# A change to a kernel

A Trainium2 kernel in raw Bass. Each change is traced through the code before it is run; then its result is given, and at the end why.

## The inputs

From the reference program:

~~~python
D_MODEL = 1024
BATCH = 1
SEQ = 1024
DEPTH = 1
CHUNK = 64
Q_BLOCK = 128
SPARSE_Q_BLOCK = 64
D_MIX = D_MODEL
A_HEADS = 4
A_QK_DIM = 64
A_V_DIM = 2 * A_QK_DIM
A_WIDTH = A_HEADS * A_V_DIM
A_QK_WIDTH = A_HEADS * 2 * A_QK_DIM
B_HEADS = 8
B_HEAD_DIM = 64
B_WIDTH = B_HEADS * B_HEAD_DIM
IDX_HEADS = 4
IDX_DIM = 64
TOPK_MAX = 256
N_BUCKETS = 32
MAX_DISTANCE = 128
N_BIAS_HEADS = A_HEADS + B_HEADS
EPS = 1e-6
SPLIT_SIZES = (A_QK_WIDTH, A_QK_WIDTH, A_WIDTH, A_WIDTH,
               B_WIDTH, B_WIDTH, B_WIDTH, B_WIDTH,
               IDX_HEADS * IDX_DIM, IDX_DIM, IDX_HEADS)
D_IN_PROJ = sum(SPLIT_SIZES)
kernel_name = "hybrid_diffattn_dsa_streaming_block"
_drawn_inputs = setup_inputs
def setup_inputs(seed: int = 0) -> dict:
    key = jax.random.key(seed)
    ks = jax.random.split(key, 12)
    f32 = jnp.float32
    x = jax.random.normal(ks[0], (BATCH, SEQ, D_MODEL), f32)
    norm_w = 1.0 + 0.01 * jax.random.normal(ks[1], (DEPTH, D_MODEL), f32)
    w_in = jax.random.normal(ks[2], (DEPTH, D_MODEL, D_IN_PROJ), f32) * D_MODEL ** -0.5
    w_out = jax.random.normal(ks[3], (DEPTH, D_MIX, D_MODEL), f32) * D_MIX ** -0.5
    lambda_q1 = 0.1 * jax.random.normal(ks[4], (DEPTH, A_QK_DIM), f32)
    lambda_k1 = 0.1 * jax.random.normal(ks[5], (DEPTH, A_QK_DIM), f32)
    lambda_q2 = 0.1 * jax.random.normal(ks[6], (DEPTH, A_QK_DIM), f32)
    lambda_k2 = 0.1 * jax.random.normal(ks[7], (DEPTH, A_QK_DIM), f32)
    subln_w = 1.0 + 0.01 * jax.random.normal(ks[8], (DEPTH, A_V_DIM), f32)
    rel_bias = 0.5 * jax.random.normal(ks[9], (N_BUCKETS, N_BIAS_HEADS), f32)
    final_norm_w = 1.0 + 0.01 * jax.random.normal(ks[10], (D_MODEL,), f32)
    return {"x": x, "norm_w": norm_w, "w_in": w_in, "w_out": w_out,
            "lambda_q1": lambda_q1, "lambda_k1": lambda_k1,
            "lambda_q2": lambda_q2, "lambda_k2": lambda_k2,
            "subln_w": subln_w, "rel_bias": rel_bias, "final_norm_w": final_norm_w}
def setup_inputs(seed=0):
    import zlib
    import numpy as np
    out = dict(_drawn_inputs(seed))
    spreads = {}
    factors = {'norm_w': 6.452,
     'lambda_k1': 5.597,
     'lambda_q2': 5.953,
     'subln_w': 8.0,
     'final_norm_w': 5.843}
    for name, (base, spread) in spreads.items():
        noise = np.random.default_rng([zlib.crc32(name.encode()), seed]).standard_normal(out[name].shape)
        drawn = base * np.exp(spread * noise) if base else spread * noise
        out[name] = __import__('jax').numpy.asarray(drawn.astype(out[name].dtype))
    for name, factor in factors.items():
        out[name] = (out[name] * factor).astype(out[name].dtype)
    return out
~~~

## The kernel

This version passes the check below. Parts that the changes do not touch are left out, as marked.

~~~python
import math
import concourse.bass as bass
import numpy as np
from concourse import mybir
SEQ, D_MODEL = 1024, 1024
P = 128
CHUNK = 64
TILES = SEQ // P
DB = D_MODEL // P
WIDTH = 512
HALF = 512
HEAD = 64
# ... lines 13 to 51 left out
def build(nc, x, norm_w, w_in, w_out, lambda_q1, lambda_k1, lambda_q2, lambda_k2, subln_w,
# ... lines 53 to 82 left out
    ident, _ = place("ident", [P, P], f32)
# ... lines 84 to 137 left out
    y_out, _ = place("y_out", [P, 2, D_MODEL], f32, at=v_at + 8192)
    y_junk, _ = place("y_junk", [P, D_MODEL], bf16, at=kT_at + 12288)
    rstd = small[:, 0:8]
# ... lines 141 to 160 left out
    with ctx:
        def sem(name):
            return ctx.enter_context(nc.semaphore(name))
        psum = ctx.enter_context(nc.psum_tensor("psum", [P, 8 * HALF], f32))
        scratch = nc.dram_tensor("bias_scratch", [P * (A_HEADS + B_HEADS) * RELS], f32, kind="Internal")
        compact = nc.dram_tensor("bias_row", [(A_HEADS + B_HEADS) * RELS], f32, kind="Internal")
        def bank(n):
            return psum[:, n * HALF:(n + 1) * HALF]
        def pair(n):
            return psum[:, n * 2 * HALF:(n + 1) * 2 * HALF]
# ... lines 171 to 185 left out
        stored = [sem(f"stored{r}") for r in range(2)]
# ... lines 187 to 204 left out
        bank_moved = sem("bank_moved")
# ... lines 206 to 221 left out
        max_ready = sem("max_ready")
        exp_done = sem("exp_done")
        combined = sem("combined")
        t_ready = sem("t_ready")
# ... lines 226 to 231 stand in the diff
        o_squared = sem("o_squared")
        o_gated = sem("o_gated")
        kh_made = sem("kh_made")
# ... lines 235 to 252 left out
        y_scaled = [sem("y_scaled_act"), sem("y_scaled_dve")]
        dve_own = sem("dve_own")
        pool_own = sem("pool_own")
        GROUPS = [(IDX_COL, IDX_COLS, "T")]
# ... lines 257 to 260 left out
        before = [0] + [6 + 8 * g for g in range(9)]
        moved = [0] + [n - 6 for n in before[1:]]
        A_GROUPS, B_GROUPS = range(1, 5), range(5, 9)
        CHUNKS = len(GROUPS) * DB
        Q_GROUP = B_GROUPS[0]
# ... lines 266 to 269 left out
        STEPS = BLOCKS * TILES
        def place_of(ph, s):
            return s // TILES, ORDER[ph][s % TILES]
        quads = {}
        n = 0
        for ph in range(2):
            for s in range(STEPS):
                nb = place_of(ph, s)[1] + 1
                quads[ph, s] = []
                for j in range(0, nb, 4):
                    for m in ([0] if ph == 0 else [0, 1]):
                        quads[ph, s].append((n, m, j, min(4, nb - j)))
                        n += 1
        def probs_of(ph, s, m):
            if ph == 1:
                return probs[:, (2 * s + m) % 4, :]
            return probs[:, s % 2 if m == 0 else 2, :]
# ... lines 287 to 298 stand in the diff
        mover, moves = {}, {}
        for q in range(n):
            mover[q] = 1 if q in short else 0
            moves[q] = sum(mover[k] == mover[q] for k in range(q + 1))
# ... lines 303 to 309 stand in the diff
        EARLY = 2 * IDX_HEADS
        def idx_scores(n, c0, c1):
            first = 1 + n % 2 if n < EARLY else 2 * (n % 4)
            return psum[:, first * HALF + c0:first * HALF + c1]
        def h_bank(n):
            return bank(n if n < DB else 3 + n % DB % 3)
        def idx_cols(half, c):
            return slice(HALF // 2 if half == 0 and c < 2 else half * HALF, (half + 1) * HALF)
        def column_block(t):
            return divmod(t, 2)
        def wait_chunk_used(eng, n):
# ... lines 321 to 323 left out
            elif g == Q_GROUP and d % 2 == 1:
# ... lines 325 to 351 left out
        def bias_by_product(i):
            return i >= HALF // P
        def near_width(i):
            return P * (i + 1) if i < SEL0 else BAND - SAME
        near_units = [2 * s + m for s in range(STEPS) for m in range(2) if place_of(1, s)[1] >= SEL0]
        near_of = {u: k for k, u in enumerate(near_units)}
# ... lines 358 to 361 left out
        CHOSEN_ORDER = (SEL0, TILES - 2, *range(SEL0 + 1, TILES - 2))
        def last_step(t):
            return (BLOCKS - 1) * TILES + ORDER[1].index(t)
# ... lines 365 to 377 stand in the diff
        @block.sync
        def _(sp):
            def load_x(t):
                sp.dma_start(xs[:, t, :], x[0, t * P:(t + 1) * P, :]).then_inc(x_loaded[t], 16)
            def load_chunk(n):
                if n in (Q0 + 2, Q0 + 3):
                    wait_split(sp, n - 1)
                elif n == Q0 + 5:
                    wait_split(sp, Q0 + 3)
                elif n >= SW and n not in FILLS:
                    wait_split(sp, same_slot(n))
                if n // DB == Q_GROUP:
                    c, h = divmod(n - Q0, 2)
                    c0 = GROUPS[Q_GROUP][0] + c * P
                    src = w_in[0, h * HALF:(h + 1) * HALF, c0:c0 + P].rearrange("(d p) c -> p d c", p=P)
                    into = wf_loaded[n % 2] if n in FILLS else w_loaded[n % SW]
                    sp.dma_start(w_staged(n).rearrange("p (d c) -> p d c", c=P), src).then_inc(into, 16)
                    return
                if n < CHUNKS:
                    c0, cols, _ = GROUPS[n // DB]
                    d = n % DB
                    src = w_in[0, d * P:(d + 1) * P, c0:c0 + cols]
# ... lines 400 to 403 left out
                sp.dma_start(w_staged(n)[:, 0:cols], src).then_inc(w_loaded[n % SW], 16)
# ... lines 405 to 411 left out
            sp.dma_start(table[:, :], rel_bias).then_inc(table_loaded, 16)
            sp.dma_start(sel[:, :], selector).then_inc(table_loaded, 16)
            sp.dma_start(subln[:, :], subln_w.to_broadcast([P, P])).then_inc(consts_loaded, 16)
            for k, row in enumerate((lambda_q1, lambda_k1, lambda_q2, lambda_k2)):
                sp.dma_start(lam4[:, k, :], row.to_broadcast([P, HEAD])).then_inc(consts_loaded, 16)
# ... lines 417 to 419 left out
            sp.wait_ge(band_out, 1)
            sp.dma_start(bass.AP(compact, 0, [[RELS, nh], [1, RELS]]), band[:, :]).then_inc(band_stored, 16)
            sp.wait_ge(band_stored, 16)
            sp.dma_start(bass.AP(scratch, 0, [[nh * RELS, P], [1, nh * RELS]]),
                         bass.AP(compact, 0, [[0, P], [1, nh * RELS]])).then_inc(band_stored, 16)
            sp.wait_ge(band_stored, 32)
            def load_bias(h):
                sp.dma_start(bias[:, h, :],
                             bass.AP(scratch, h * RELS + P - 1, [[nh * RELS - 1, P], [1, BAND]])
                             ).then_inc(bias_loaded, 16)
            def keep_bias(h):
                sp.dma_start(near_high[:, h % 3, :],
                             bass.AP(scratch, h * RELS + P - 1, [[nh * RELS - 1, P], [1, BAND]])
                             ).then_inc(bias_kept[h // 3], 16)
            def copy_keys(ph, b):
                _, k0, k1 = stacks[ph][b % 2]
                sp.wait_ge(kh_made, ph * BLOCKS + b + 1)
                sp.dma_start(k0[HEAD:P, :].bitcast(f32), k0[0:HEAD, :].bitcast(f32)).then_inc(kh_copied[b % 2], 16)
                sp.dma_start(k1[0:HEAD, :].bitcast(f32), k1[HEAD:P, :].bitcast(f32)).then_inc(kh_copied[b % 2], 16)
            sp.wait_ge(bank_ready, before[1])
# ... lines 440 to 453 left out
            sp.wait_ge(max_ready, 2 * TILES)
# ... lines 455 to 457 left out
            sp.wait_ge(s_ready, units_before(0, BLOCKS - 1))
# ... lines 459 to 466 left out
            wait_chunk_used(sp, CHUNKS - 1)
# ... lines 468 to 475 left out
            sp.wait_ge(s_ready, 4 * STEPS)
            sp.dma_start(fw[:, :], final_norm_w.rearrange("(o n) -> o n", o=1).to_broadcast([P, D_MODEL])
                         ).then_inc(fw_loaded, 16)
            for t in range(TILES + 1):
                if t < TILES:
                    if t >= 2:
                        sp.wait_ge(y_summed, 2 * t - 2)
# ... lines 483 to 493 stand in the diff
            def link(ins):
                own[0] += 1
                ins.then_inc(pool_own, 1)
                pool.wait_ge(pool_own, own[0])
            link(pool.memset(ident[:, :], 0.0))
            pool.affine_select(out=ident[:, :], in_=ident[:, :], compare_op=ALU.not_equal, fill=1.0,
# ... lines 500 to 503 left out
            pool.tensor_scalar(xs[:, 2, :], xs[:, 2, :], rstd[:, 2:3], 0.0, ALU.mult, ALU.add
# ... lines 505 to 511 left out
            def rounded(out, src):
                return pool.tensor_scalar(out, src, 1.0, 0.0, ALU.mult, ALU.add)
            def rest(out, src, high):
                return pool.tensor_tensor(out, src, high.bitcast(f32), ALU.subtract)
            def split_q(ph, b, half, steps=(0, 1), last=1):
                c = slice(half * HALF, (half + 1) * HALF)
                q1, k0, _ = stacks[ph][b % 2]
                part = q_part[:, :] if ph == 1 or b == 0 else k0[0:HEAD, c]
                if 0 in steps:
                    link(rounded(q1[HEAD:P, c], qT[HEAD:P, b, c]))
                    link(rest(q1[0:HEAD, c], qT[HEAD:P, b, c], q1[HEAD:P, c]))
                    link(rounded(part, qT[0:HEAD, b, c]))
                if 1 in steps:
                    link(rest(qT_r[HEAD:P, b, c], qT[0:HEAD, b, c], part))
# ... lines 526 to 529 left out
                    else:
                        link(ins)
            def split_k(ph, b, half, steps=(0, 1), last=1):
                c = slice(half * HALF, (half + 1) * HALF)
                _, k0, k1 = stacks[ph][b % 2]
                if 0 in steps:
                    link(rounded(k0[0:HEAD, c], kT[0:HEAD, b, c]))
                    link(rounded(k1[HEAD:P, c], kT[HEAD:P, b, c]))
                    link(rest(k1_low[b % 2][HEAD:P, c], kT[HEAD:P, b, c], k1[HEAD:P, c]))
                if 1 in steps:
                    link(rest(kT_r[0:HEAD, b, c], kT[0:HEAD, b, c], k0[0:HEAD, c]))
# ... lines 541 to 544 left out
                    else:
                        link(ins)
            def split_part(ph, b, j):
                if j == 0 and b == 1:
                    wait_chunk_used(pool, (A_GROUPS, B_GROUPS)[ph][-1] * DB + DB - 1)
                elif j == 0:
# ... lines 551 to 553 left out
            UPPER_DONE = 1 + max(k for k, i in enumerate(ORDER[0]) if i >= HALF // P)
# ... lines 555 to 561 left out
            def project_low(ph):
                last = (A_GROUPS, B_GROUPS)[ph][-1]
                for d in range(DB):
# ... lines 565 to 567 left out
                    if d in (1, 3):
                        pool.wait_ge(bank_moved, moved[last - 1])
# ... lines 570 to 592 left out
            for s in range(STEPS):
                b, i = place_of(0, s)
                g = mixA[:, i, b * P:(b + 1) * P]
                if s == 0:
                    pool.wait_ge(bank_moved, moved[B_GROUPS[0]])
                pool.wait_ge(o_moved, s + 1)
                pool.tensor_tensor(g, g, o_tmp[:, s % 4, :], ALU.mult).then_inc(o_gated, 1)
# ... lines 600 to 614 left out
            for n in range(Q0 + 5, B_GROUPS[-1] * DB):
                low(n)
                if n // DB in B_GROUPS[1:3] and n % 4 == 2:
# ... lines 618 to 627 left out
                    for s in steps:
                        b, i = place_of(0, s)
                        g = mixA[:, i, b * P:(b + 1) * P]
                        pool.tensor_tensor(g, g, subln[:, :], ALU.mult).then_inc(mixA_done, 1)
# ... lines 632 to 658 left out
            for s in range(STEPS):
                b, piece = divmod(s, TILES)
# ... lines 661 to 683 left out
        def _(act):
# ... lines 685 to 709 left out
            def root_pair(t):
                act.wait_ge(x_var, TILES // 2 + (t - TILES // 2) // 2 + 1)
                act.activation(rstd[:, t:t + 2], varx[:, t:t + 2], ACT.Sqrt).then_inc(x_root, 1)
# ... lines 713 to 716 left out
            act.activation(nw[:, :], bank(7)[:, 0:DB], ACT.Copy).then_inc(nw_moved, 1)
# ... lines 718 to 735 left out
            for t in range(TILES - 2, TILES):
                act.activation(xs[:, t, :], xs[:, t, :], ACT.Copy, scale=rstd[:, t:t + 1]).then_inc(x_scaled[2], 1)
            for n in range(DB, DB + 2):
                high_h(n)
            def move(g):
                kind = GROUPS[g][2]
                for t in range(4 if g == Q_GROUP else 0, 8):
# ... lines 743 to 759 left out
                    ins.then_inc(bank_moved, 1)
            def move_fill(f):
                act.wait_ge(bank_ready, before[Q_GROUP] + f + 1)
                c, half = column_block(f)
                act.activation(qT[:, c, half * HALF:(half + 1) * HALF], bank(FILL_BANK), ACT.Copy,
                               scale=-QK_SCALE).then_inc(bank_moved, 1)
# ... lines 766 to 798 left out
            def move_ik(twin):
                act.wait_ge(bank_ready, 1)
                act.activation(ikT[twin * HEAD:(twin + 1) * HEAD, 0:HALF],
                               bank(IDX_BANKS[0][0])[0:HEAD, :], ACT.Copy).then_inc(idx_moved, 1)
# ... lines 803 to 829 left out
            def exp(ph, s, m):
# ... lines 831 to 839 left out
                if ph == 1 and s >= 2:
                    act.wait_ge(t_ready, [q for q, k, _, _ in quads[1, s - 2] if k == m][-1] + 1)
                act.activation(probs_of(ph, s, m)[:, 0:length], score_of(u, 0, length), ACT.Exp,
                               bias=negmax[:, u % 4:u % 4 + 1], scale=-1.0,
                               accum_out=rsum[:, u % 8:u % 8 + 1]).then_inc(exp_done, 1)
            def turned(ph, quads):
                for q, m, j, nj in quads:
                    if mover[q] == 0:
                        act.wait_ge(t_ready, q + 1)
                        if q >= 4:
                            act.wait_ge(pv_done, q - 3)
                        act.activation(probsT[ph][:, q % 4, 0:nj * P], bank(T_BANK + q % 2)[:, 0:nj * P], ACT.Copy
                                       ).then_inc(t_moved[0], 1)
# ... lines 853 to 860 left out
            for s in range(STEPS + 2):
                qs = quads[0, s - 1] if 1 <= s <= STEPS else []
                turned(0, qs)
# ... lines 864 to 873 left out
                elif s == 16:
                    high(Q0 + 3)
                elif s == STEPS - 2:
# ... lines 877 to 882 left out
            project(list(B_GROUPS), True)
            exp(1, 0, 0)
            exp(1, 0, 1)
            def mix_high(t):
# ... lines 887 to 889 left out
                act.activation(mx_hi[:, t % 2, 0:BLOCKS, :],
                               bank(2 * t % 4)[:, :].rearrange("p (c q) -> p c q", q=P), ACT.Copy
                               ).then_inc(mixT_hi, 1)
# ... lines 893 to 905 stand in the diff
            for t in range(TILES + 1):
                if 2 <= t < TILES:
                    mix_high(t)
                if t >= 1:
                    k = t - 1
                    for p, (c0, c1) in enumerate(pieces(k)):
# ... lines 912 to 915 left out
                        act.activation(y_junk[:, 0:c1 - c0], y[:, k % 2, c0:c1],
# ... lines 917 to 920 left out
                    act.activation(rstd[:, k:k + 1], ssA[:, n:n + 1], ACT.Sqrt, bias=t_a[:, 1:2],
                                   scale=1.0 / D_MODEL).then_inc(y_root, 1)
                    act.wait_ge(y_weighed, 2 * k + 1)
                    act.wait_ge(y_rstd, t)
                    first = y_out[:, k % 2, 0:CUT]
                    act.activation(first, first, ACT.Copy, scale=rstd[:, k:k + 1]).then_inc(y_scaled[0], 1)
                    act.wait_ge(y_scaled[0], t)
                    act.dma_start(out[0, k * P:t * P, 0:CUT], first).then_inc(stored[k % 2], 16)
        @block.tensor
        def _(pe):
            pe.wait_ge(consts_made, 1)
            def turn_x(tt, d):
                ins = pe.transpose(h_bank(tt // 4 * DB + d)[:, tt % 4 * P:(tt % 4 + 1) * P],
                                   xs[:, tt, d * P:(d + 1) * P], ident[:, :])
                if tt % 4 == 3:
                    ins.then_inc(hT_ready, 1)
            for _ in range(WARM_TURNS):
                pe.transpose(bank(6)[:, 0:P], ident[:, :], ident[:, :])
            def stay_warm(count):
                for _ in range(count):
                    pe.transpose(bank(6)[:, HALF - P:HALF], ident[:, :], ident[:, :])
# ... lines 942 to 945 left out
            pe.transpose(bank(7)[:, 0:DB], nw8[:, :], ident[0:DB, 0:DB]).then_inc(nw_turned, 1)
# ... lines 947 to 1028 left out
            def fill(f, d):
                c, half = column_block(f)
                n = Q0 + 2 * c + d // 4
                if d == 0 and f >= 1:
                    pe.wait_ge(bank_moved, moved[Q_GROUP] + f)
                elif d == 0:
                    pe.wait_ge(bank_moved, moved[A_GROUPS[-1]] + FILL_BANK + 1)
# ... lines 1036 to 1067 left out
            def project(g):
                c0, cols, kind = GROUPS[g]
                for d in range(DB):
# ... lines 1071 to 1073 left out
                    for t in range(8):
                        if d == 0 and g == A_GROUPS[0]:
                            pe.wait_ge(idx_relu, (TILES - SEL0) * IDX_HEADS - 3 + t // 2)
                        elif d == 0 and g == B_GROUPS[1]:
                            if t < FILL_BANK:
                                pe.wait_ge(bank_moved, moved[g - 1] + 4 + t + 1)
                            elif t == O_BANK:
                                pe.wait_ge(o_moved, STEPS)
                            elif t >= T_BANK:
                                wait_moved(quads_A - 1)
                        elif d == 0:
                            pe.wait_ge(bank_moved, moved[g - 1] + t + 1)
                        if kind == "T":
                            c, half = column_block(t)
                            ws = slice(c * P, (c + 1) * P)
                            hs = slice(half * HALF, (half + 1) * HALF)
                            o = bank(t)
                            passes = [(w_hi[:, r, ws], big_hi[:, d, hs]), (w_hi[:, r, ws], big_lo[:, d, hs]),
                                      (w_lo[:, r, ws], big_hi[:, d, hs])]
                        else:
                            hs = slice(t * P, (t + 1) * P)
                            o = bank(t)
                            passes = [(big_hi[:, d, hs], w_hi[:, r, :]), (big_hi[:, d, hs], w_lo[:, r, :]),
                                      (big_lo[:, d, hs], w_hi[:, r, :])]
                        for k, (a, b) in enumerate(passes):
# ... lines 1099 to 1116 left out
            turn_iw(range(SEL0, TILES // 2), bank(2))
# ... lines 1118 to 1129 left out
            turn_iw(range(TILES // 2, TILES), bank(5))
            for n in range(EARLY, (TILES - SEL0) * IDX_HEADS):
                score_idx(n)
            for g in A_GROUPS:
                project(g)
            def scores(ph, s, m):
# ... lines 1136 to 1142 stand in the diff
                    pe.wait_ge(exp_done, bank_free[u] + 1)
                if s % TILES == 0 and m == 0:
                    pe.wait_ge(kh_made, ph * BLOCKS + b + 1)
                    pe.wait_ge(kh_copied[b % 2], 32 * (ph * BLOCKS // 2 + b // 2 + 1))
                    pe.wait_ge(split, ph * BLOCKS + b + 1)
                q1, k0, k1 = stacks[ph][b % 2]
                q, k, low = (qT_r[:, b, :], k0, kT_r[:, b, :]) if m == 0 else (q1, k1, k1_low[b % 2])
                qt = slice(i * P, (i + 1) * P)
                if s == 0 and ph == 0 and m == 0:
                    pe.wait_ge(biasA_split, 1)
                for c in range(0, length, HALF):
                    w = min(HALF, length - c)
                    o = score_of(u, c, c + w)
                    pe.matmul(o, q[:, qt], k[:, c:c + w], start=True, stop=False)
                    near = max(c, length - near_width(i))
                    banded = ph == 0 and bias_by_product(i) and near < c + w
                    ins = pe.matmul(o, q[:, qt], low[:, c:c + w], start=False, stop=not banded)
                    if banded:
                        bs = slice(BAND - length + near, BAND - length + c + w)
                        pe.matmul(score_of(u, near, c + w), ident_r[:, :], biasA_hi[:, b, bs], start=False, stop=False)
                        ins = pe.matmul(score_of(u, near, c + w), ident_r[:, :], biasA_lo[:, b, bs], start=False,
                                        stop=True)
                ins.then_inc(s_ready, 1)
            def turn(ph, s, quad):
                q, m, j, nj = quad
                if ph == 0:
                    pe.wait_ge(combined, s + 1)
                else:
                    pe.wait_ge(exp_done, (STEPS + s) * 2 + m + 1)
                if q >= 2:
                    wait_moved(q - 2)
                p = probs_of(ph, s, m)
                for k in range(nj):
                    ins = pe.transpose(bank(T_BANK + q % 2)[:, k * P:(k + 1) * P],
                                       p[:, (j + k) * P:(j + k + 1) * P], ident[:, :])
                ins.then_inc(t_ready, 1)
            def weigh(s, quad):
                q, m, j, nj = quad
                b, i = place_of(0, s)
# ... lines 1182 to 1184 left out
                for k in range(nj):
                    ins = pe.matmul(bank(O_BANK)[:, 0:P], probsT[0][:, q % 4, k * P:(k + 1) * P],
                                    v[:, j + k, b * P:(b + 1) * P], start=(j + k == 0), stop=(j + k == i))
                ins.then_inc(pv_done, 1)
            def weigh_heads(s, first, second):
                b, i = place_of(1, s)
# ... lines 1191 to 1196 stand in the diff
                    for q, m, _, _ in (first, second):
                        cols = slice(b * P + m * HEAD, b * P + (m + 1) * HEAD)
                        ins = pe.matmul(bank(O_BANK)[m * HEAD:(m + 1) * HEAD, 0:P], v[:, j + k, cols],
                                        probsT[1][:, q % 4, k * P:(k + 1) * P],
                                        start=(j + k == 0), stop=(j + k == i))
                        if k == nj - 1:
# ... lines 1203 to 1209 stand in the diff
                if t < 2:
                    pe.wait_ge(exp_done, bank_user(2 * t % 4) + 1)
                else:
                    pe.wait_ge(mixT_lo, t - 1)
                for c in range(4):
                    ins = pe.transpose(bank(2 * t % 4)[:, c * P:(c + 1) * P], mixA[:, t, c * P:(c + 1) * P],
                                       ident[:, :])
                ins.then_inc(mixT_ready, 1)
            def attend_all():
                scores(0, 0, 0)
                scores(0, 0, 1)
                for s in range(STEPS + 1):
                    t = s - 1
                    qs = quads[0, t] if t >= 0 else []
                    if s + 1 < STEPS:
                        scores(0, s + 1, 0)
                    if t == 0:
                        pe.wait_ge(bank_moved, moved[A_GROUPS[-1] + 1])
                    if s == STEPS:
                        pe.wait_ge(exp_done, 2 * STEPS)
                        rest_of_query(Q0 + 4, 0)
                    for quad in qs[0:2]:
                        turn(0, t, quad)
# ... lines 1233 to 1236 left out
                    if s + 1 < STEPS:
                        scores(0, s + 1, 1)
                    for quad in qs:
                        weigh(t, quad)
            FIRST_TURNS = 10
# ... lines 1242 to 1254 stand in the diff
                        for _ in range(FIRST_TURNS):
                            pe.transpose(bank(T_BANK + 1)[:, 0:P], ident[:, :], ident[:, :])
                    if long:
# ... lines 1258 to 1264 stand in the diff
                        turn_shares(t)
                        turn(1, t, qs[3])
                    if s == STEPS - 1:
                        pe.wait_ge(mixA_done, STEPS)
                        turn_mix(0)
                    elif s == STEPS:
                        turn_mix(1)
                    for k in range(0, len(qs), 2):
                        weigh_heads(t, qs[k], qs[k + 1])
            attend_all()
            project_rest()
            for g in B_GROUPS[1:]:
                project(g)
            attend_chosen()
            for t in range(TILES):
# ... lines 1280 to 1282 left out
                for half, (c0, c1) in enumerate(pieces(t)):
                    if t == 0 and half == 0:
                        pe.wait_ge(gate_scaled, STEPS)
                    elif t == 0:
# ... lines 1287 to 1289 left out
                    cols = slice(c0, c1)
                    o = y_bank(t, half, c1 - c0)
                    for e in range(DB):
# ... lines 1293 to 1296 left out
                        for k, (a, w) in enumerate(((mx_hi, big_hi), (mx_hi, big_lo), (mx_lo, big_hi))):
# ... lines 1298 to 1301 left out
        def _(dve):
            own = [0]
            def link(ins):
                own[0] += 1
                ins.then_inc(dve_own, 1)
                dve.wait_ge(dve_own, own[0])
            def inverse_root(root, var, done, a):
                link(dve.reciprocal(root, root))
                link(dve.scalar_tensor_tensor(out=a, in0=root, scalar=-0.5, in1=root, op0=ALU.mult, op1=ALU.mult))
                link(dve.tensor_tensor(a, a, var, ALU.mult))
                ins = dve.scalar_tensor_tensor(out=root, in0=a, scalar=1.5, in1=root, op0=ALU.add, op1=ALU.mult)
                if done is None:
                    link(ins)
# ... lines 1315 to 1317 left out
            def low_h(n):
                half, d = divmod(n, DB)
                cols = slice(half * HALF, (half + 1) * HALF)
                dve.wait_ge(hT_hi, n + 1)
                dve.scalar_tensor_tensor(out=big_lo[:, d, cols], in0=h_bank(n), scalar=nw[:, d:d + 1],
                                         in1=big_hi[:, d, cols].bitcast(f32), op0=ALU.mult,
# ... lines 1324 to 1374 left out
            def move_iwT(half):
# ... lines 1376 to 1378 left out
                dve.tensor_scalar(iwT[:, cols], o, IDX_SCALE, None, ALU.mult).then_inc(iwT_moved, 1)
# ... lines 1380 to 1426 left out
            dve.tensor_copy(band[:, :], bank(2)[0:nh, P:P + RELS]).then_inc(band_out, 1)
# ... lines 1428 to 1434 left out
            for twin in range(2):
                dve.tensor_copy(ikT[twin * HEAD:(twin + 1) * HEAD, HALF:SEQ],
                                bank(IDX_BANKS[1][0])[0:HEAD, :]).then_inc(ik_moved, 1)
# ... lines 1438 to 1478 left out
            def soften(ph, s, m):
# ... lines 1480 to 1488 left out
                if u >= 4:
                    dve.wait_ge(exp_done, u - 3)
# ... lines 1491 to 1503 left out
            def invert(ph, s):
                c = 2 * s % 8
                dve.wait_ge(exp_done, 2 * (ph * STEPS + s) + 2)
                inverted[ph, s] = later(dve.reciprocal(rinv[:, c:c + 2], rsum[:, c:c + 2]))
            def turned(ph, quads):
                for q, m, j, nj in quads:
                    if mover[q] == 1:
                        dve.wait_ge(t_ready, q + 1)
                        if q >= 4:
                            dve.wait_ge(pv_done, q - 3)
                        dve.tensor_copy(probsT[ph][:, q % 4, 0:nj * P], bank(T_BANK + q % 2)[:, 0:nj * P]
                                        ).then_inc(t_moved[1], 1)
            def factor(s):
                c = 2 * s % 8
                dve.wait_ge(dve_own, inverted[0, s])
                factor_done[s] = later(dve.scalar_tensor_tensor(
                    out=comb_c[:, s % 2:s % 2 + 1], in0=rsum[:, c:c + 1], scalar=neglam,
                    in1=rinv[:, c + 1:c + 2], op0=ALU.mult, op1=ALU.mult))
            def combine(s):
                dve.wait_ge(dve_own, factor_done[s])
                length = P * (place_of(0, s)[1] + 1)
                p1, p2 = (probs_of(0, s, m)[:, 0:length] for m in range(2))
                dve.scalar_tensor_tensor(out=p1, in0=p2, scalar=comb_c[:, s % 2:s % 2 + 1], in1=p1,
                                         op0=ALU.mult, op1=ALU.add).then_inc(combined, 1)
            def finishA(s):
# ... lines 1529 to 1532 left out
                dve.tensor_scalar(o_tmp[:, s % 4, :], bank(O_BANK)[:, 0:P],
                                  rinv[:, 2 * s % 8:2 * s % 8 + 1], None, ALU.mult).then_inc(o_moved, 1)
            ROUNDS = TOPK // 8
            FIRST = ROUNDS // 2
            assert 8 * FIRST == P * (SEL0 + 1) - TOPK
# ... lines 1538 to 1542 left out
            for s in range(STEPS):
                if s >= 2:
                    finishA(s - 2)
                if s == 3 * TILES - 1:
                    dve.wait_ge(bias_kept[1], 16)
                    link(dve.memset(near_high[0:CHUNK, 0, BAND - CHUNK:BAND], MASKED))
# ... lines 1549 to 1559 left out
            link(dve.tensor_scalar(ssA, ssA, 1.0 / P, EPS, ALU.mult, ALU.add))
# ... lines 1561 to 1565 left out
            link(dve.memset(bias[0:CHUNK, A_HEADS:nh, BAND - CHUNK:BAND], MASKED))
            select(ROUNDS - FIRST - 3, SEL0 + 1, done=(TILES - 2,))
            dve.wait_ge(chosen, 2)
            select(1, SEL0 + 1, TILES - 2, done=range(SEL0 + 1, TILES - 2))
            select(1, TILES - 1)
            last_score = score[:, score_off[TILES - 1]:score_off[TILES - 1] + SEQ]
# ... lines 1572 to 1582 stand in the diff
            def scale_gate(s):
                b, i = place_of(1, s)
                g = mixB[:, b, i * P:(i + 1) * P]
                dve.wait_ge(shares_turned, s + 1)
                dve.tensor_tensor(g, bank(BACK_BANK)[:, 0:P], g, ALU.mult).then_inc(gate_scaled, 1)
            def finishB(s):
                b, i = place_of(1, s)
                g = mixB[:, b, i * P:(i + 1) * P]
                dve.wait_ge(gate_scaled, s + 1)
                dve.wait_ge(pv_done, quads_through(1, s))
                dve.tensor_tensor(g, bank(O_BANK)[:, 0:P], g, ALU.mult).then_inc(o_moved, 1)
            def mix_low(t):
                dve.wait_ge(mixT_hi, t + 1)
                dve.tensor_tensor(mx_lo[:, t % 2, 0:BLOCKS, :],
                                  bank(2 * t % 4)[:, :].rearrange("p (c q) -> p c q", q=P),
                                  mx_hi[:, t % 2, 0:BLOCKS, :].bitcast(f32), ALU.subtract
                                  ).then_inc(mixT_lo, 1)
            dve.wait_ge(mask_made, len(CHOSEN_ORDER))
            dve.wait_ge(last_mask_made, 1)
            far_min(1, 0, 0)
# ... lines 1603 to 1610 stand in the diff
                    invert(1, s - 1)
                    share(s - 1)
                if s >= 2:
                    finishB(s - 2)
                turned(1, qs)
# ... lines 1616 to 1623 left out
            for t in range(TILES + 1):
                if 2 <= t < TILES:
                    mix_low(t)
                if t >= 1:
                    k = t - 1
                    dve.wait_ge(xres_loaded[k % 2], 16 * (k // 2 + 1))
                    if k >= 2:
                        dve.wait_ge(y_squared, 2 * k - 2)
                        for half in range(2):
                            dve.wait_ge(y_scaled[half], k - 1)
                    n = last_piece(k)
                    for p, (c0, c1) in enumerate(pieces(k)):
                        q = 2 * k + p
                        dve.wait_ge(y_ready, q + 1)
                        dve.tensor_tensor(y[:, k % 2, c0:c1], y_bank(k, p, c1 - c0), xres[:, k % 2, c0:c1], ALU.add
                                          ).then_inc(y_summed, 1)
                        if p == 0:
                            dve.wait_ge(fw_loaded, 16)
                            if k >= 2:
                                dve.wait_ge(stored[k % 2], 32 * (k // 2))
                        dve.wait_ge(y_summed, q + 1)
                        dve.tensor_tensor(y_out[:, k % 2, c0:c1], y[:, k % 2, c0:c1], fw[:, c0:c1], ALU.mult
                                          ).then_inc(y_weighed, 1)
                        dve.wait_ge(y_squared, q + 1)
                        if p == 0:
                            link(dve.tensor_scalar(halfvar0, ssA[:, q:q + 1], -0.5 / D_MODEL, -0.5 * EPS, ALU.mult,
                                                   ALU.add))
                            dve.tensor_scalar(t_a[:, 1:2], ssA[:, q:q + 1], 1.0 / D_MODEL, EPS, ALU.mult, ALU.add
                                              ).then_inc(y_var, 1)
                        elif q < n:
                            link(dve.scalar_tensor_tensor(out=halfvar0, in0=ssA[:, q:q + 1], scalar=-0.5 / D_MODEL,
                                                          in1=halfvar0, op0=ALU.mult, op1=ALU.add))
                            dve.wait_ge(y_var, q - k)
                            dve.scalar_tensor_tensor(out=t_a[:, 1:2], in0=ssA[:, q:q + 1], scalar=1.0 / D_MODEL,
                                                     in1=t_a[:, 1:2], op0=ALU.mult, op1=ALU.add
                                                     ).then_inc(y_var, 1)
                    link(dve.scalar_tensor_tensor(out=halfvar, in0=ssA[:, n:n + 1], scalar=-0.5 / D_MODEL,
                                                  in1=halfvar0, op0=ALU.mult, op1=ALU.add))
                    dve.wait_ge(y_root, k + 1)
# ... lines 1663 to 1671 stand in the diff
    import concourse.bacc as bacc
    from concourse.bass_utils import run_bass_kernel_spmd
    nc = bacc.Bacc("TRN2", target_bir_lowering=False, num_devices=1, dynamic_dma_scratch_size=1024)
# ... lines 1675 to 1681 left out
    args.append(nc.dram_tensor("out_y", (1, SEQ, D_MODEL), f32, kind="ExternalOutput").ap())
# ... lines 1683 to 1685 left out
~~~

## The check

Each version is built for the chip and then run in the instruction-level simulator with its race detector on. The run must end, and the outputs must be finite and agree with the reference within bounds. A version can fail by a data race, a semaphore race, a deadlock, NaN or inf, wrong values, a read of memory that it has not written, or a refusal by the build. The simulator fills memory that was never written with NaN and refuses most reads of bytes that still belong to an earlier tile.

## Change 1, to the kernel above

~~~diff
--- before.py
+++ after.py
@@ -226,6 +226,7 @@
         t_moved = [sem("t_moved_act"), sem("t_moved_dve")]
         pv_done = sem("pv_done")
         o_moved = sem("o_moved")
+        ones_made = sem("ones_made")
         shares_made = sem("shares_made")
         shares_turned = sem("shares_turned")
         gate_scaled = sem("gate_scaled")
@@ -287,12 +288,19 @@
         S_BANKS, BACK_BANK, O_BANK, T_BANK = (4, 4), 4, 5, 6
         score_bank, bank_free = {}, {}
         last = [-1] * S_BANKS[1]
+        BESIDE = {2 * STEPS + 2: O_BANK, 2 * STEPS + 3: BACK_BANK}
+        assert place_of(1, 1)[1] == 0
         for u in range(4 * STEPS):
+            if u in BESIDE:
+                bank_free[u] = -1
+                continue
             need = 1 if place_of(u // (2 * STEPS), u // 2 % STEPS)[1] < HALF // P else 2
             first = min(range(S_BANKS[u // (2 * STEPS)] - need + 1), key=lambda k: (max(last[k:k + need]), k))
             score_bank[u], bank_free[u] = first, max(last[first:first + need])
             last[first:first + need] = [u] * need
         def score_of(u, c0, c1):
+            if u in BESIDE:
+                return bank(BESIDE[u])[:, HALF - P + c0:HALF - P + c1]
             return psum[:, score_bank[u] * HALF + c0:score_bank[u] * HALF + c1]
         quads_A = quads[0, STEPS - 1][-1][0] + 1
         short = {quads[1, s][1][0] for s in range(STEPS) if len(quads[1, s]) == 2}
@@ -303,7 +311,7 @@
         def wait_moved(q):
             nc.tensor.wait_ge(t_moved[mover[q]], moves[q])
         def bank_user(n):
-            return max(u for u in range(4 * STEPS)
+            return max(u for u in score_bank
                        if score_bank[u] <= n < score_bank[u] + (1 if place_of(1, u // 2 % STEPS)[1] < HALF // P else 2))
         def quads_through(ph, s):
             return quads[ph, s][-1][0] + 1
@@ -365,13 +373,16 @@
         CUT = HALF // 2
         def pieces(t):
             return ((0, HALF), (HALF, D_MODEL)) if t < TILES - 1 else (
-                (0, HALF), (HALF, HALF + CUT), (HALF + CUT, D_MODEL))
+                (0, HALF), (HALF, HALF + CUT), (HALF + CUT, D_MODEL - P), (D_MODEL - P, D_MODEL))
+        def scaled_parts(t):
+            middle = (CUT + D_MODEL) // 2
+            return ((CUT, D_MODEL),) if t < TILES - 1 else ((CUT, middle), (middle, D_MODEL))
         def last_piece(t):
             return 2 * t + len(pieces(t)) - 1
         def y_bank(t, p, width):
-            return bank(4 + 2 * (t % 2) + p)[:, 0:width] if p < 2 else bank(0)[:, 0:width]
+            return bank(4 + 2 * (t % 2) + p)[:, 0:width] if p < 2 else bank(p - 2)[:, 0:width]
         REST_AHEAD = 2
-        OUT_TIMES = [(0, 4), (1, 4), (1, 6), (2, 4), (2, 6)] + [(3, piece) for piece in range(7)]
+        OUT_TIMES = [(0, 4), (1, 4), (1, 6), (2, 6)] + [(3, piece) for piece in range(8)]
         LATE = CHUNKS + len(OUT_TIMES)
         WARM_TURNS, BETWEEN = 36, (4, 5)
         block = ctx.enter_context(nc.Block())
@@ -483,11 +494,12 @@
                     sp.dma_start(xres[:, t % 2, :], x[0, t * P:(t + 1) * P, :]
                                  ).then_inc(xres_loaded[t % 2], 16)
                 if t >= 1:
-                    sp.wait_ge(y_scaled[1], t)
-                    sp.dma_start(out[0, (t - 1) * P:t * P, CUT:D_MODEL], y_out[:, (t - 1) % 2, CUT:D_MODEL]
-                                 ).then_inc(stored[(t - 1) % 2], 16)
+                    for n, (c0, c1) in enumerate(scaled_parts(t - 1)):
+                        sp.wait_ge(y_scaled[1], t + n)
+                        sp.dma_start(out[0, (t - 1) * P:t * P, c0:c1], y_out[:, (t - 1) % 2, c0:c1]
+                                     ).then_inc(stored[(t - 1) % 2], 16)
             sp.wait_ge(stored[0], 16 * TILES)
-            sp.wait_ge(stored[1], 16 * TILES)
+            sp.wait_ge(stored[1], 16 * (TILES + 1))
         @block.gpsimd
         def _(pool):
             own = [0]
@@ -893,13 +905,15 @@
             for s in range(STEPS + 1):
                 qs = quads[1, s - 1] if s >= 1 else []
                 if len(qs) == 4:
-                    turned(1, qs)
+                    turned(1, qs if s < STEPS - 1 else qs[2:4])
                 if s + 1 < STEPS:
                     exp(1, s + 1, 0)
                 elif s < STEPS:
                     mix_high(0)
                 if s < STEPS and len(quads[1, s]) == 2:
                     turned(1, quads[1, s])
+                elif s == STEPS - 2:
+                    turned(1, quads[1, s][0:2])
                 if s + 1 < STEPS:
                     exp(1, s + 1, 1)
             mix_high(1)
@@ -1136,7 +1150,10 @@
                 b, i = place_of(ph, s)
                 length = P * (i + 1)
                 u = (ph * STEPS + s) * 2 + m
-                if ph == 1 and bank_free[u] < 2 * STEPS or bank_free[u] < 0:
+                if u in BESIDE:
+                    pe.wait_ge(bank_moved, moved[B_GROUPS[-1]] + BESIDE[u] + 1)
+                    pe.wait_ge(ones_made, 1)
+                elif ph == 1 and bank_free[u] < 2 * STEPS or bank_free[u] < 0:
                     end = score_bank[u] + (1 if length <= HALF else 2)
                     pe.wait_ge(bank_moved, moved[(A_GROUPS, B_GROUPS)[ph][-1]] + end)
                 if bank_free[u] >= 0:
@@ -1191,6 +1208,8 @@
                 j, nj = first[2:]
                 if j == 0:
                     pe.wait_ge(o_moved, STEPS + s)
+                    if s == 0:
+                        pe.wait_ge(exp_done, 2 * STEPS + 3)
                 wait_moved(first[0])
                 wait_moved(second[0])
                 for k in range(nj):
@@ -1203,7 +1222,10 @@
                             ins.then_inc(pv_done, 1)
             def turn_shares(s):
                 pe.wait_ge(shares_made, s + 1)
-                pe.wait_ge(gate_scaled, s)
+                if s == 0:
+                    pe.wait_ge(exp_done, 2 * STEPS + 4)
+                else:
+                    pe.wait_ge(gate_scaled, s)
                 pe.transpose(bank(BACK_BANK)[:, 0:P], shares.rearrange("p m d -> p (m d)"), ident[:, :]
                              ).then_inc(shares_turned, 1)
             def turn_mix(t):
@@ -1242,13 +1264,15 @@
             def attend_chosen():
                 scores(1, 0, 0)
                 scores(1, 0, 1)
+                scores(1, 1, 0)
+                scores(1, 1, 1)
                 for s in range(STEPS + 1):
                     t = s - 1
                     qs = quads[1, t] if t >= 0 else []
                     long = len(qs) == 4
                     for quad in qs[0:1 if long else 2]:
                         turn(1, t, quad)
-                    if s + 1 < STEPS:
+                    if 1 <= s < STEPS - 1:
                         scores(1, s + 1, 0)
                     if s == 0:
                         pe.wait_ge(bank_moved, moved[B_GROUPS[-1] + 1])
@@ -1258,7 +1282,7 @@
                         turn(1, t, qs[1])
                     elif qs:
                         turn_shares(t)
-                    if s + 1 < STEPS:
+                    if 1 <= s < STEPS - 1:
                         scores(1, s + 1, 1)
                     if long:
                         turn(1, t, qs[2])
@@ -1572,11 +1596,15 @@
             dve.tensor_scalar(mask[:, score_off[TILES - 1]:score_off[TILES - 1] + SEQ], last_score, TAKEN, MASKED,
                               ALU.not_equal, ALU.mult).then_inc(last_mask_made, 1)
             ones = bank(BACK_BANK)[:, P:2 * P]
+            dve.wait_ge(bank_moved, moved[B_GROUPS[-1]] + BACK_BANK + 1)
+            dve.memset(ones, 1.0).then_inc(ones_made, 1)
             def share(s):
                 c = 2 * s % 8
                 dve.wait_ge(dve_own, inverted[1, s])
                 if s >= 1:
                     dve.wait_ge(shares_turned, s)
+                else:
+                    dve.wait_ge(ones_made, 1)
                 dve.tensor_tensor(shares[:, :, :], ones.rearrange("p (m d) -> p m d", m=2),
                                   rinv[:, c:c + 2].unsqueeze(2).broadcast_to([P, 2, HEAD]), ALU.mult
                                   ).then_inc(shares_made, 1)
@@ -1603,8 +1631,6 @@
             soften(1, 0, 0)
             far_min(1, 0, 1)
             soften(1, 0, 1)
-            dve.wait_ge(bank_moved, moved[9])
-            link(dve.memset(ones, 1.0))
             for s in range(STEPS + 2):
                 qs = quads[1, s - 1] if 1 <= s <= STEPS else []
                 if 1 <= s <= STEPS:
@@ -1663,9 +1689,9 @@
                     refine(rstd[:, k:k + 1], halfvar, y_rstd)
                     dve.wait_ge(y_rstd, k + 1)
                     dve.wait_ge(y_weighed, n + 1)
-                    rest_of_row = y_out[:, k % 2, CUT:D_MODEL]
-                    dve.tensor_scalar(rest_of_row, rest_of_row, rstd[:, k:k + 1], None, ALU.mult
-                                      ).then_inc(y_scaled[1], 1)
+                    for c0, c1 in scaled_parts(k):
+                        part = y_out[:, k % 2, c0:c1]
+                        dve.tensor_scalar(part, part, rstd[:, k:k + 1], None, ALU.mult).then_inc(y_scaled[1], 1)
 INPUTS = ["x", "norm_w", "w_in", "w_out", "lambda_q1", "lambda_k1", "lambda_q2", "lambda_k2",
           "subln_w", "rel_bias", "final_norm_w"]
 def kernel(**inputs):
~~~

### Trace

1. The hunks, in order.
 - A semaphore `ones_made` is added.
 - `BESIDE` puts score units 66 and 67 (ph 1, step 1) in banks 5 and 4, columns 384:512, and the allocator skips them.
 - `bank_user` iterates over `score_bank`.
 - `pieces(7)` gains a fourth piece, `scaled_parts` is new, `y_bank` may use bank 1, and `OUT_TIMES` changes.
 - SP stores by `scaled_parts`, and its final `stored[1]` wait grows.
 - ACT handles the quads of step 30 in two halves.
 - PE `scores` gets waits for BESIDE units; `weigh_heads(0)` and `turn_shares(0)` wait on `exp_done`; `attend_chosen` issues step 1's scores up front.
 - DVE's `ones` memset moves earlier, with a new semaphore, and the last scaling is split in two.

2. Constants. Four blocks of eight tiles give STEPS = 32. `before` is 0, 6, 14, ..., 70, and `moved` is 0, 0, 8, ..., 56, 64. So `moved[B_GROUPS[-1]]` = `moved[8]` = 56, and bank n of group 8 is free at 57 + n.

3. Do units 66 and 67 overwrite group 8's results? The PE waits for 56+5+1 = 62 before bank 5 and 61 before bank 4 (62 was already met). ACT moves banks in order, so those reads have ended. Earlier O_BANK readers are behind `pe.wait_ge(o_moved, STEPS)` in `project`. The regions are 128 columns, and the assert fixes i = 0, so length = 128 and `score_of(u, 0, 128)` stays inside columns 384:512. This closes.

4. The `ones` memset writes bank 4, columns 128:256, after `bank_moved` reaches 61. Can the PE write bank 4 meanwhile? Unit 67 waits on `ones_made`, as does 66. The matmul with start=True clears bits over the bank, not data; the PSUM page of the Trainium skill says exactly this, so the 1.0 values survive. `share(0)` waits on `ones_made` before reading them, replacing the removed `link`. Closed.

5. Can the earlier memset wait deadlock? DVE now stops for `bank_moved` 61 before `mask_made` and before `soften(1, 0, 0)`. ACT makes those moves inside `project(list(B_GROUPS), True)`, ahead of `exp(1, 0, 0)`. The PE finishes `project(8)` before `attend_chosen`, and `last_mask_made` is raised before the new wait. No printed producer of 61 needs phase-1 DVE work. Closed on the printed lines.

6. Reuse of bank 5. `weigh_heads(0)` writes columns 0:128 after `exp_done` 67. Increment 67 is the exp of unit 66, which follows that unit's soften. No DVE or ACT reader of bank 5 remains. Closed.

7. Reuse of bank 4. `turn_shares(0)` waits for `exp_done` 68, the exp of unit 67, and `shares_made` 1, the end of the `ones` read. For s = 1, `gate_scaled` 1 orders the PE behind `scale_gate(0)`. Can `exp_done` 68 depend on the waiting PE? On ACT at s = 0 a short step 0 needs its turns, which the PE issues at its s = 1 before `turn_shares(0)`; a long step 0 puts nothing there. No cycle.

8. Can ACT and DVE meet in bank 4? `share(0)` waits for `exp_done` 66 through `invert`, while the exp of unit 67 may still read columns 384:512. DVE reads 128:256. Nothing orders these two reads. The Trainium skill's PSUM page says that two engines on one bank and quadrant collide, reads against reads included. Both are reads of disjoint columns with no stale value possible by ordering; whether the check's detector counts a read pair is not settled by the printed lines. This stays open as a risk.

9. Score coverage. Steps 0 and 1 are issued first, then s = 1..30 issue steps 2..31. All 64 units appear once in order, so `s_ready` and `exp_done` counts stay valid. Skipped units leave `last` untouched, so unit 68 takes a bank last held by a phase-0 unit or by 64 or 65; both branches have a wait. `bank_user` can no longer index a missing key.

10. ACT quads. At s = 30, a long step 30 has quads [0:2] turned between `exp(1, 31, 0)` and `exp(1, 31, 1)`. The PE at its s = 31 issues those two turns needing only `exp_done` of step 30, and step 29 was weighed at s = 30. At ACT s = 31 the remaining [2:4] follow. At s = 32, `qs` is step 31: if it were long, `qs[2:4]` would drop two quads and hang. If short, it is handled at s = 31. The value `ORDER[1][7]` is left out. Hence a hang would need a long last step, and no printed line shows one.

11. Last tile, k = 7. Pieces are 0:512, 512:768, 768:896, 896:1024, so q = 14..17 and n = 17. `y_var` stands at 7 before it, then 8, 9, 10; DVE waits for q-k = 8 at p = 1 and 9 at p = 2, each already raised. `y_weighed` reaches 18 = n+1. `ssA[:, 17]` fits: phase A normalises a column per step, which points to 32 columns. ACT's wait before its root is left out.

12. Bank 1 for piece 3. `turn_mix` uses banks 0 and 2 only. The last exps precede `mix_high(1)` on ACT, then `mixT_hi`, `mixT_lo` and the PE's wait for `turn_mix`. The scores in bank 1 are dead by tile 7. Piece 2 keeps bank 0 as before. Closed.

13. Stores. `scaled_parts(7)` is 256:640 and 640:1024; ACT covers 0:256. SP waits for `y_scaled[1]` 8 and 9, and DVE raises 7+2 = 9. `stored[1]` gets 4·32+16 = 144 = 16·9, and `stored[0]` 128. DVE's wait of 96 at k = 7 counts tiles 1, 3 and 5 only. Closed.

14. `OUT_TIMES` had 5+7 = 12 entries and has 4+8 = 12, so `LATE` is unchanged. The new time (3, 7) is s = 31, which `divmod(s, TILES)` reaches. The Pool body at that time is left out.

15. Weighing. No printed line gives a certain fault. The open points are the read pair in bank 4 and the unseen last entry of `ORDER[1]`. The riskiest new access is unit 67 beside `ones` and the shares, closed against writes by `ones_made` and `exp_done` 68. The forecast is a pass.

Verdict before the run: it passes the check (chance of passing: 77 in 100).

### Result

The version failed with a data race.

~~~text
PsumBankConflict: PSUM bank conflict (core 0): DVE READ(psum) and the earlier Activation READ(psum) both use PSUM bank 4, partitions 0-31, and nothing orders them: the earlier instruction is Activation instruction #350 and engine DVE is only synchronized with Activation instructions through #348.
Prior Instruction I-2233 : ACT Activation wait:S[max_ready]>=68 out=[dt.float32@probs_60_set+3072:[[4096, 128], [1, 128]], dt.float32@small_70_set+31:[[128, 128], [1, 1]]] in=[dt.float32@psum_set+2432:[[4096, 128], [1, 128]], dt.float32@small_70_set+27:[[128, 128], [1, 1]], -1, 0] func=ActivationFunctionType.Exp  update:S[exp_done]++1
Current Instruction I-8758 : DVE TensorTensor wait:S[ones_made]>=1 out=[dt.float32@shares_100_set:[[128, 128], [1, 128]]] in=[dt.float32@psum_set+2176:[[4096, 128], [1, 128]], dt.float32@small_70_set+36:[[128, 128], [1, 2], [0, 64]]] op=AluOpType.mult  update:S[shares_made]++1
~~~

## Trying a fix

Step 8 found this fault. The DVE read I-8758 is `share(0)` on `ones`; Activation #350, waiting for `max_ready` 68, is unit 67's exp; both use bank 4. DVE's knowledge through #348 stops short. A repair must order `share(0)` behind `exp_done` 68.

~~~diff
--- before.py
+++ after.py
@@ -1606,4 +1606,5 @@
                 else:
                     dve.wait_ge(ones_made, 1)
+                    dve.wait_ge(exp_done, 2 * STEPS + 4)
                 dve.tensor_tensor(shares[:, :, :], ones.rearrange("p (m d) -> p m d", m=2),
                                   rinv[:, c:c + 2].unsqueeze(2).broadcast_to([P, 2, HEAD]), ALU.mult
~~~

The 68th `exp_done` is raised by unit 67's exp, so its read of bank 4 ends before `share(0)`. Later DVE reads there follow `shares_turned`, already behind 68. A deadlock is unlikely: in the failing run that exp came before `share(0)`, and its printed waits need nothing that `share(0)` raises. The remaining risk is a fault hidden later, in the split last tile, whose ACT root wait is left out, or in the Pool body at time (3, 7). Chance of passing: 85 in 100.

The patched version passed the check.

The run confirms that the added wait removes the conflict and does not end in a deadlock or expose another fault; the patched version was not run on a chip. The patch cures the fault with one wait and keeps the whole change. It gives up the overlap of `share(0)`, and the DVE work queued behind it, with the exps of units 66 and 67. The same wait placed before `invert(1, 0)` would order the pair as well, but that was not run. The word "must" in the try is too strong: keeping unit 67 and `ones` in different banks would also remove the pair.

## Why change 1 failed

The deciding rule, from the PSUM page of the Trainium skill, goes by bank and 32-partition quadrant, not by column, and counts two reads. Before the change the allocator kept every score unit in banks 0 to 3, away from `BACK_BANK`. On a chip, an overlap in time would raise error 1004 and can return wrong data to either reader.

The trace in hindsight. Step 8 found the exact pair and the rule, then failed to close it as a fault: "Both are reads of disjoint columns with no stale value possible by ordering". It left the detector's view of a read pair unsettled, although the page it cited names reads against reads, and the same step already had DVE waiting only for `exp_done` 66 where unit 67 raises 68. The printed waits and the cited page were enough to forecast the fault; that the left-out lines of `soften` and of the DVE loop add no order is shown by the message.

Step 15 then says that no printed line gives a certain fault and forecasts a pass; the forecast is false, and the printed waits leave the pair unordered. Its closure by `exp_done` 68 holds against writes only, as it says: that wait stands on PE in `turn_shares` and came too late for DVE's read in `share(0)`.

The possible hang of step 10 rests on the last entry of `ORDER[1]`. The patched version leaves those ACT lines alone and passes, so it did not occur.

To carry over. When a change puts a score tile into spare columns of a PSUM bank that another engine also uses, every cross-engine pair in that bank and quadrant needs an order that reaches the later engine, directly or through other engines, reads against reads and disjoint columns included.
